# A change to a kernel

A Trainium2 kernel in raw Bass. Each change is traced through the code before it is run; then its result is given, and at the end why.

## The inputs

From the reference program:

~~~python
D_MODEL = 1024
BATCH = 1
SEQ = 128
DEPTH = 1
DEC_BATCH = 1
DEC_SEQ = 512
PAST_LEN = 256
GRID_W = 64
NA_HEADS = 8
HEAD_DIM = 64
NA_WIDTH = NA_HEADS * HEAD_DIM
WIN_ROWS = 8
WIN_COLS = 16
POOL_WINDOWS = (2, 4, 8, 16)
N_POOL_GROUPS = 4
POOL_GROUP_DIM = 128
POOL_WIDTH = N_POOL_GROUPS * POOL_GROUP_DIM
POOL_OUT_DIM = D_MODEL // N_POOL_GROUPS
N_EXPERTS = 16
CAPACITY_FACTOR = 2
D_EXPERT = 2752
N_MOD = 6
Q_BLOCK = 128
IN_WIDTH = 3 * NA_WIDTH + POOL_WIDTH + 2 * D_MODEL
EPS = 1e-6
NEG_INF = -1e30
kernel_name = "hybrid_na_pool_ecmoe_diffusion_step"
_drawn_inputs = setup_inputs
def setup_inputs(seed: int = 0) -> dict:
    key = jax.random.key(seed)
    ks = jax.random.split(key, 24)
    def nrm(k, shape, s):
        return jax.random.normal(k, shape, jnp.float32) * s
    return {
        'x_prompt': nrm(ks[0], (BATCH, SEQ, D_MODEL), 1.0),
        'x_sample': nrm(ks[1], (DEC_BATCH, DEC_SEQ, D_MODEL), 1.0),
        'cache_k': nrm(ks[2], (DEC_BATCH, DEPTH, PAST_LEN, NA_HEADS, HEAD_DIM), 1.0),
        'cache_v': nrm(ks[3], (DEC_BATCH, DEPTH, PAST_LEN, NA_HEADS, HEAD_DIM), 1.0),
        'c': nrm(ks[4], (DEC_BATCH, D_MODEL), 1.0),
        'c_ctx': nrm(ks[5], (D_MODEL,), 1.0),
        'norm1_g': 1.0 + nrm(ks[6], (DEPTH, D_MODEL), 0.02),
        'norm2_g': 1.0 + nrm(ks[7], (DEPTH, D_MODEL), 0.02),
        'w_ada': nrm(ks[8], (DEPTH, D_MODEL, N_MOD * D_MODEL), 0.5 * D_MODEL ** -0.5),
        'b_ada': nrm(ks[9], (DEPTH, N_MOD * D_MODEL), 0.02),
        'w_in': nrm(ks[10], (DEPTH, D_MODEL, IN_WIDTH), D_MODEL ** -0.5),
        'q_norm_g': 1.0 + nrm(ks[11], (DEPTH, HEAD_DIM), 0.02),
        'k_norm_g': 1.0 + nrm(ks[12], (DEPTH, HEAD_DIM), 0.02),
        'rpb': nrm(ks[13], (DEPTH, NA_HEADS, 2 * WIN_ROWS - 1, 2 * WIN_COLS - 1), 0.1),
        'w_att_proj': nrm(ks[14], (DEPTH, NA_WIDTH, D_MODEL), NA_WIDTH ** -0.5),
        'w_pool': nrm(ks[15], (DEPTH, N_POOL_GROUPS, POOL_GROUP_DIM, POOL_OUT_DIM), POOL_GROUP_DIM ** -0.5),
        'pool_scale': 1.0 + nrm(ks[16], (DEPTH, D_MODEL), 0.02),
        'w_out': nrm(ks[17], (DEPTH, D_MODEL, D_MODEL), D_MODEL ** -0.5),
        'w_router': nrm(ks[18], (DEPTH, D_MODEL, N_EXPERTS), D_MODEL ** -0.5),
        'w_gate_e': nrm(ks[19], (DEPTH, N_EXPERTS, D_MODEL, D_EXPERT), D_MODEL ** -0.5),
        'w_up_e': nrm(ks[20], (DEPTH, N_EXPERTS, D_MODEL, D_EXPERT), D_MODEL ** -0.5),
        'w_down_e': nrm(ks[21], (DEPTH, N_EXPERTS, D_EXPERT, D_MODEL), D_EXPERT ** -0.5),
    }
def setup_inputs(seed=0):
    import zlib
    import numpy as np
    out = dict(_drawn_inputs(seed))
    spreads = {}
    factors = {'cache_k': 5.817,
     'cache_v': 4.794,
     'norm1_g': 2.865,
     'norm2_g': 8.0,
     'q_norm_g': 8.0,
     'k_norm_g': 3.116,
     'rpb': 200.0,
     'pool_scale': 8.0}
    for name, (base, spread) in spreads.items():
        noise = np.random.default_rng([zlib.crc32(name.encode()), seed]).standard_normal(out[name].shape)
        drawn = base * np.exp(spread * noise) if base else spread * noise
        out[name] = __import__('jax').numpy.asarray(drawn.astype(out[name].dtype))
    for name, factor in factors.items():
        out[name] = (out[name] * factor).astype(out[name].dtype)
    return out
~~~

## The kernel

This version passes the check below. Parts that the changes do not touch are left out, as marked.

~~~python
from contextlib import ExitStack
import numpy as np
import concourse.bass as bass
from concourse import mybir
D = 1024
KD = D // 128
LAT, CTX = 512, 128
TOK = LAT + CTX
NT = TOK // 128
GRID_W, GRID_R = 64, 8
H, DH = 8, 64
PAST = 256
NE = 16
F = 2752
CAP_L, CAP_C = 2 * LAT // NE, 2 * CTX // NE
SLOTS = CAP_L + CAP_C
FC = 512
NCH = -(-F // FC)
NFB = -(-F // 128)
RING = 6
SLOT = KD * 512
PIECE = SLOT // 2
WBUF = 3
STREAM = 3
EPS = 1e-6
UNITS = 4 * H
WINDOW_BASE = (0, 8, 24, 32)
BIAS_VARIANT = (0, 1, 1, 2)
POOL_HALO = 8
ADA1 = [("ada", n) for n in range(4)]
QKV = [("in", 1), ("in", 0), ("in", 2)]
GATES = [("in", n) for n in range(3, 8)]
ADA2 = [("ada", n) for n in range(4, 12)]
TAIL = [("att", 0), ("out", 0), ("out", 1)]
CHUNKS = ADA1 + QKV + GATES + ADA2 + TAIL
C_QKV, C_GATES, C_ADA2, C_TAIL = 4, 7, 12, 20
USES = [len([i for i in range(len(CHUNKS)) if i % STREAM == s]) if s < STREAM else 0 for s in range(RING)]
def start(c):
    return 0 if c == 0 else F - (NCH - c) * FC
def width(c):
    return start(c + 1) - start(c) if c + 1 < NCH else FC
def fblocks(c):
    w = width(c)
    n = 128 if w % 128 == 0 else w // 2
    return [(f, n) for f in range(0, w, n)]
ORDER = [("gate", 0), ("up", 0)]
for _c in range(1, NCH):
    ORDER += [("gate", _c), ("up", _c), ("down", _c - 1)]
ORDER += [("down", NCH - 1)]
PIECES = []
for _j, (_kind, _c) in enumerate(ORDER):
    if _kind == "down":
        _n = len(fblocks(_c))
        PIECES += [(_j, _kind, _c, b, 2) for b in range(0, _n, 2)]
# ... lines 55 to 58 left out
NP = len(PIECES)
assert NP % WBUF == 0 and len(ORDER) % RING == 0
FIRST = {p[1:3]: min(i for i, q in enumerate(PIECES) if q[1:3] == p[1:3]) for p in PIECES}
LAST = {p[1:3]: max(i for i, q in enumerate(PIECES) if q[1:3] == p[1:3]) for p in PIECES}
SCALE_AT = 1
SCATTER_AT = 4
def step_kernel(nc, a, out):
    f32, f32r, u32 = mybir.dt.float32, mybir.dt.float32r, mybir.dt.uint32
    ALU = mybir.AluOpType
    ACT = mybir.ActivationFunctionType
    AX = mybir.AxisListType.X
    ds = bass.ds
    w_ada = a["w_ada"][0].rearrange("(k p) n -> p k n", p=128)
    w_in = a["w_in"][0].rearrange("(k p) n -> p k n", p=128)
# ... lines 73 to 80 left out
    NR = H * 15 * 31
    with ExitStack() as ctx:
        top = [-(-nc.sbuf_base // 64) * 64]
        def place(name, offset, shape, dt=f32):
            return nc.alloc_sbuf_tensor_at(name, shape, dt, offset=offset)
        def sb(name, shape, dt=f32):
            n = 4 * int(np.prod(shape[1:]))
            top[0] += -(-n // 32) * 32
            return place(name, top[0] - -(-n // 32) * 32, shape, dt)
        def sem(name):
            return ctx.enter_context(nc.semaphore(name))
        rpb_pad = nc.dram_tensor("rpb_pad", [1, NR + 32], f32, kind="Internal").ap()
        xn_rows = nc.dram_tensor("xn_rows", [TOK, D], f32, kind="Internal").ap()
# ... lines 94 to 100 left out
        gates = sb("gates", [SLOTS, NE + 1])
        places = sb("places", [SLOTS, NE + 2])
        places_int = sb("places_int", [SLOTS, NE + 2], u32)
        place_now = sb("place_now", [SLOTS, 1], u32)
# ... lines 105 to 115 left out
        x_rows = sb("x_rows", [SLOTS, D])
        xe_hi = sb("xe_hi", [128, KD, SLOTS], f32r)
        xe_lo = sb("xe_lo", [128, KD, SLOTS], f32r)
        hid = sb("hid", [SLOTS, 2, FC])
        hT_hi = sb("hT_hi", [128, 2, 4, SLOTS], f32r)
        hT_lo = sb("hT_lo", [128, 2, 4, SLOTS], f32r)
        y_f = sb("y_f", [128, D])
        y_hi = sb("y_hi", [SLOTS, D], f32r)
        y_lo = sb("y_lo", [SLOTS, D], f32r)
        back = sb("back", [SLOTS, TOK], f32r)
        iota = sb("iota", [SLOTS, TOK])
        gate2_row = sb("gate2_row", [SLOTS, D])
        assert max(top[0], end_of_mixer) <= nc.sbuf_usable_end
        slots = [ring[:, s * SLOT:(s + 1) * SLOT] for s in range(RING)]
        stream = [mixer[:, s * SLOT:(s + 1) * SLOT] for s in range(STREAM)]
        xe_f = y_f[:, 0:KD * SLOTS].rearrange("p (k s) -> p k s", s=SLOTS)
        def at(buf, start, *shape):
            n = 1
            for s in shape:
                n *= s
            v = buf[:, start:start + n]
            if len(shape) == 2:
                return v.rearrange("p (a b) -> p a b", b=shape[1])
            if len(shape) == 3:
                return v.rearrange("p (a b c) -> p a b c", b=shape[1], c=shape[2])
            return v
# ... lines 142 to 198 left out
        ps = ctx.enter_context(nc.psum_tensor("ps", [128, 8, 512], f32))
# ... lines 200 to 229 left out
        rows_saved = [sem("rows_saved0"), sem("rows_saved1")]
        gate2_ready, iota_loaded = sem("gate2_ready"), sem("iota_loaded")
        dve_step = sem("dve_step")
        hi_ready, lo_ready, pieces_used = sem("hi_ready"), sem("lo_ready"), sem("pieces_used")
        slots_refilled, gathers_begun = sem("slots_refilled"), sem("gathers_begun")
        place_ready, gathered, xe_turned = sem("place_ready"), sem("gathered"), sem("xe_turned")
        xe_scaled, xe_mod, xe_high, xe_ready = sem("xe_scaled"), sem("xe_mod"), sem("xe_high"), sem("xe_ready")
        silu_ready, h_done, h_turned = sem("silu_ready"), sem("h_done"), sem("h_turned")
        h_high, hT_ready = sem("h_high"), sem("hT_ready")
        y_scaled, y_high, y_ready = sem("y_scaled"), sem("y_high"), sem("y_ready")
        back_ready, scattered, added = sem("back_ready"), sem("scattered"), sem("added")
        block = ctx.enter_context(nc.Block())
        def chunk_read(i):
            if i < C_QKV:
                return mod_done, i + 1
            if i < C_GATES:
                return proj_done, NT * (i - C_QKV + 1)
            if i < C_ADA2:
                return gate_done, 4 * (i - C_GATES + 1)
            if i < C_TAIL:
                return mod_done, C_QKV + i - C_ADA2 + 1
            return (branches_done, KD) if i == C_TAIL else (out_done, NT)
        def chunk_slot(i):
            return stream[i % STREAM].rearrange("p (k n) -> p k n", n=512)
        def expert_dst(j):
            kind, c = ORDER[j]
            n = D if kind == "down" else width(c)
            blocks = len(fblocks(c)) if kind == "down" else KD
            return slots[j % RING][:, 0:blocks * n].rearrange("p (b n) -> p b n", n=n)
        def load_expert(eng, e, j, free_at=None):
            kind, c = ORDER[j]
            dst = expert_dst(j)
            if free_at is not None:
                eng.wait_ge(lo_ready, free_at)
                eng.sem_inc(slots_refilled, 1)
            if kind == "down":
                n = fblocks(c)[0][1]
                dst = dst[0:n]
                src = w_down[ds(e, 1), start(c):start(c) + width(c), :].rearrange("e (b p) n -> (e p) b n", p=n)
            else:
                w = w_gate if kind == "gate" else w_up
                src = w[ds(e, 1), :, :, start(c):start(c) + width(c)].rearrange("e p k f -> (e p) k f")
            eng.dma_start(dst, src).then_inc(slot_loaded[j % RING], 16)
        def arrived(e, j):
            return e * (16 * (len(ORDER) // RING)) + 16 * (USES[j % RING] + j // RING + 1)
        def piece_shape(p):
            j, kind, c, b0, nb = PIECES[p]
            return (fblocks(c)[0][1], nb * D) if kind == "down" else (128, nb * width(c))
        def piece(p):
            j, kind, c, b0, nb = PIECES[p]
            return expert_dst(j)[0:piece_shape(p)[0], b0:b0 + nb, :].rearrange("p b n -> p (b n)")
        def pieces_before(j):
            return len([p for p in PIECES if p[0] < j])
        @block.sync
        def _(sp):
            for r in range(GRID_R):
                sp.dma_start(x[r:128:GRID_R, 0:4, :], xs[r]).then_inc(x_loaded, 16)
            sp.dma_start(x[:, 4, :], a["x_prompt"][0]).then_inc(x_loaded, 16)
            for i, (kind, n) in enumerate(CHUNKS):
                if i >= STREAM:
                    sp.wait_ge(*chunk_read(i - STREAM))
                s = i % STREAM
                if kind == "att":
                    sp.dma_start(stream[s].rearrange("p (k n) -> p k n", n=D), w_att).then_inc(slot_loaded[s], 16)
                else:
                    w = {"ada": w_ada, "in": w_in, "out": w_out}[kind]
                    sp.dma_start(chunk_slot(i), w[:, :, n * 512:(n + 1) * 512]).then_inc(slot_loaded[s], 16)
                if i == 2:
                    sp.dma_start(k_past, a["cache_k"][0, 0].rearrange("(t p) h d -> p t (h d)", p=128)
                                 ).then_inc(past_loaded, 16)
                    sp.dma_start(v_past, a["cache_v"][0, 0].rearrange("(t p) h d -> p t (h d)", p=128)
                                 ).then_inc(past_loaded, 16)
                if i == C_QKV + 1:
                    sp.wait_ge(pad_written, 48)
                    for r in range(GRID_R):
                        for h in range(H):
                            src = bass.AP(rpb_pad.tensor, (h * 15 + 7 - r) * 31, [[1, 16], [31, GRID_R], [1, 48]])
                            sp.dma_start(rpb_wide[r:128:GRID_R, h], src).then_inc(wide_loaded, 16)
                if i == C_GATES + 1:
                    sp.wait_ge(bias_ready, 3)
                    sp.dma_start(w_pool, a["w_pool"][0].rearrange("g p n -> p g n")).then_inc(pool_loaded, 16)
            sp.wait_ge(gate_done, 20)
            sp.dma_start(w_router, a["w_router"][0].rearrange("(k p) n -> p k n", p=128)).then_inc(router_loaded, 16)
            sp.wait_ge(merged, KD)
            for j in (2, 3, 4, 5):
                load_expert(sp, 0, j)
            sp.wait_ge(out_done, NT)
            for j in (0, 1):
                load_expert(sp, 0, j)
            sp.wait_ge(best_ready, 1)
            sp.wait_ge(rows_saved[0], 16 * 3)
            sp.wait_ge(rows_saved[1], 16 * 2)
            sp.dma_start(iota[:, :], a["const_iota"]).then_inc(iota_loaded, 16)
            J = len(ORDER)
            with sp.Fori(0, NE - 1) as e:
                for j in range(RING, J + RING):
                    free_at = e * NP + pieces_before(j - RING + 1)
                    load_expert(sp, e + j // J, j % J, free_at)
            for j in range(RING, J):
                load_expert(sp, NE - 1, j, (NE - 1) * NP + pieces_before(j - RING + 1))
            sp.wait_ge(added, 1 + (NE + 1) * 2 * NT)
            for r in range(GRID_R):
                sp.dma_start(ys[r], x[r:128:GRID_R, 0:4, :]).then_inc(stored, 16)
            sp.dma_start(out["y_prompt"][0], x[:, 4, :]).then_inc(stored, 16)
            sp.wait_ge(stored, 16 * (GRID_R + 1 + 1))
            sp.wait_ge(kstate_stored, 16)
        @block.tensor
        def _(pe):
            mm, tr = nc.tensor.matmul, nc.tensor.transpose
            def chunk_arrived(i):
                pe.wait_ge(slot_loaded[i % STREAM], 16 * (i // STREAM + 1))
# ... lines 341 to 351 left out
            def modulation(i0, i1):
                for i in range(i0, i1):
                    chunk_arrived(i)
                    w = chunk_slot(i)
                    for b in range(4):
                        n = CHUNKS[i][1] * 4 + b
                        for k in range(KD):
                            last = mm(ps[:, 6, 2 * n:2 * n + 2], w[:, k, b * 128:(b + 1) * 128], condT[:, :, k],
                                      start=(k == 0), stop=(k == KD - 1))
                    last.then_inc(mod_done, 1)
# ... lines 362 to 400 left out
            NU = UNITS + 2
            for u in range(NU + 3):
# ... lines 403 to 427 left out
                if 2 <= u <= NU + 1:
                    m = u - 2
                    pe.wait_ge(probsT_ready, m + 1)
                    j = m // H
                    if m % H == 0 and j >= 2:
                        pe.wait_ge(att_scaled, j - 1)
                    if m < UNITS:
# ... lines 435 to 445 left out
                    last.then_inc(pv_done, 1)
                if u >= 3 and (u - 3) % H == H - 1 or u == NU + 2:
                    j = min((u - 3) // H, 4)
                    pe.wait_ge(att_scaled, j + 1)
# ... lines 450 to 535 left out
            def turn_gathered(e):
                pe.wait_ge(gathered, 16 * (e + 1))
                for d in range(KD):
                    last = tr(ps[:, d // 4 * 2, d % 4 * SLOTS:(d % 4 + 1) * SLOTS], x_rows[:, d * 128:(d + 1) * 128],
                              ident[0:SLOTS, 0:SLOTS])
                last.then_inc(xe_turned, 1)
            def turn_hidden(e, c):
                pe.wait_ge(h_done, e * NCH + c + 1)
                for b, (f, n) in enumerate(fblocks(c)):
                    last = tr(ps[0:n, 6, b * SLOTS:(b + 1) * SLOTS], hid[:, c % 2, f:f + n], ident[0:SLOTS, 0:SLOTS])
                last.then_inc(h_turned, 1)
            def scatter(e, i):
                pe.wait_ge(added, e * 2 * NT + i + 1)
                t, half = divmod(i, 2)
                for n, y in enumerate((y_hi, y_lo)):
                    last = mm(ps[:, 7, :], back[:, t * 128:(t + 1) * 128], y[:, half * 512:(half + 1) * 512],
                              start=(n == 0), stop=(n == 1))
                last.then_inc(scattered, 1)
            pe.wait_ge(gate2_ready, 1)
            turn_gathered(0)
            with pe.Fori(0, NE) as e:
                for p, (j, kind, c, b0, nb) in enumerate(PIECES):
                    hi, lo = w_hi[:, p % WBUF, :], w_lo[:, p % WBUF, :]
                    last_piece = p == LAST[kind, c]
                    if kind == "down":
                        if p == FIRST[kind, c]:
                            pe.wait_ge(hT_ready, e * NCH + c + 1)
                            if c == 0:
                                pe.wait_ge(y_scaled, e + 1)
                        kb = fblocks(c)[0][1]
                        first_of_all, last_of_all = c == 0 and b0 == 0, c == NCH - 1 and last_piece
                        pairs = [(hT_hi, hi), (hT_lo, hi)], [(hT_hi, lo)]
                        for part in range(2):
                            pe.wait_ge((hi_ready, lo_ready)[part], e * NP + p + 1)
                            for b in range(nb):
                                for half in range(2):
                                    for n, (h, w) in enumerate(pairs[part]):
                                        last = mm(ps[0:SLOTS, 4 + half, :], h[0:kb, c % 2, b0 + b, :],
                                                  w[0:kb, b * D + half * 512:b * D + (half + 1) * 512],
                                                  start=(first_of_all and part == 0 and b == 0 and n == 0),
                                                  stop=(last_of_all and part == 1 and b == nb - 1))
                    else:
                        bank, w0 = c % 2 + (2 if kind == "up" else 0), width(c)
                        if p == FIRST[kind, c]:
                            if c < 2:
                                pe.wait_ge(xe_ready, e + 1)
                            else:
                                pe.wait_ge(h_done, e * NCH + c - 1)
                        pairs = [(xe_hi, hi), (xe_lo, hi)], [(xe_hi, lo)]
                        for part in range(2):
                            pe.wait_ge((hi_ready, lo_ready)[part], e * NP + p + 1)
                            for b in range(nb):
                                for n, (h, w) in enumerate(pairs[part]):
                                    last = mm(ps[0:SLOTS, bank, 0:w0], h[:, b0 + b, :], w[:, b * w0:(b + 1) * w0],
                                              start=(b0 + b == 0 and part == 0 and n == 0),
                                              stop=(last_piece and part == 1 and b == nb - 1))
                    last.then_inc(pieces_used, 1)
                    if 0 <= p - SCATTER_AT < 2 * NT:
                        if p == SCATTER_AT:
                            pe.wait_ge(y_ready, e + 1)
                            pe.wait_ge(back_ready, e + 1)
                        scatter(e, p - SCATTER_AT)
                    if kind == "gate" and c >= 1 and last_piece:
                        turn_hidden(e, c - 1)
                    if (kind, c) == ("up", NCH - 1) and last_piece:
                        turn_gathered(e + 1)
                    if (kind, c) == ("down", NCH - 2) and last_piece:
                        turn_hidden(e, NCH - 1)
            pe.wait_ge(y_ready, NE + 1)
            pe.wait_ge(back_ready, NE + 1)
            for i in range(2 * NT):
                scatter(NE, i)
        @block.scalar
        def _(act):
            A = nc.scalar.activation
            pieces = [("c", 0), ("c_ctx", 8), ("norm1_g", 16), ("norm2_g", 24), ("pool_scale", 32), ("b_ada", 40)]
            for name, r in pieces:
                src = a[name] if name == "c_ctx" else a[name][0]
                act.dma_start(rows[r:r + src.shape[0] // 128, :], src.rearrange("(k p) -> k p", p=128)
                              ).then_inc(rows_loaded, 16)
            for i, name in enumerate(("q_norm_g", "k_norm_g")):
                for half in range(2):
                    act.dma_start(rows[88 + i:89 + i, half * DH:(half + 1) * DH], a[name]).then_inc(rows_loaded, 16)
            act.dma_start(keep[:, :], a["const_keep"]).then_inc(consts_loaded, 16)
            act.dma_start(misc[:, 4096:4544], a["const_mixer"]).then_inc(consts_loaded, 16)
            act.dma_start(kg_row, a["k_norm_g"].broadcast_to([128, DH])).then_inc(consts_loaded, 16)
            act.dma_start(rpb_pad[:, 16:16 + NR], rpb_flat).then_inc(pad_written, 16)
            act.dma_start(rpb_pad[:, 0:16], rpb_flat[:, 0:16]).then_inc(pad_written, 16)
            act.dma_start(rpb_pad[:, 16 + NR:32 + NR], rpb_flat[:, NR - 16:NR]).then_inc(pad_written, 16)
            act.wait_ge(x_loaded, 16 * (GRID_R + 1))
            for t in range(NT):
                A(xn[t % 2], x[:, t, :], ACT.Square, accum_out=ss1[:, t:t + 1]).then_inc(squared1, 1)
                act.wait_ge(squared1, t + 1)
            act.wait_ge(ms1_ready, 1)
            A(rs1, ss1, ACT.Sqrt).then_inc(root1, 1)
            act.wait_ge(vec_ready, 1)
            A(sigT, vecT[:, 0:2 * KD], ACT.Sigmoid).then_inc(cond_sig, 1)
            for t in range(NT):
                act.wait_ge(x_turned, t + 1)
                b = 2 * (t % 3)
                A(hT[:, :, t * 128:(t + 1) * 128].rearrange("p (a k) n -> p a k n", a=2),
                  ps[:, b:b + 2, :].rearrange("p a (k n) -> p a k n", n=128), ACT.Copy).then_inc(h_copied, 1)
            for t in range(2):
                act.wait_ge(past_turned, t + 1)
                A(kT[:, :, TOK + t * 128:TOK + (t + 1) * 128],
                  ps[:, 7 * t, :].rearrange("p (k n) -> p k n", n=128), ACT.Copy).then_inc(past_ready, 1)
            def turned_out(m):
                act.wait_ge(qk_turned, m + 1)
                dst = (kT, qT)[m // NT][:, :, m % NT * 128:(m % NT + 1) * 128]
                A(dst, ps[:, 4 + m % 2, :].rearrange("p (k n) -> p k n", n=128), ACT.Copy,
                  scale=gT[:, 0, 1 - m // NT:2 - m // NT]).then_inc(qkT_ready, 1)
            for i in range(3 * NT):
                act.wait_ge(proj_done, i + 1)
                if i < 2 * NT:
                    if i >= 2:
                        act.wait_ge(qk_ms, i - 1)
                    A(squares[i % 2], ps[:, i % 4, :], ACT.Square).then_inc(qk_squared, 1)
# ... lines 653 to 664 left out
            NU = UNITS + 2
# ... lines 666 to 697 left out
                    A(g[:, LAT:TOK], con, ACT.Sigmoid).then_inc(gate_copied, 1)
            for i in range(4):
                act.wait_ge(row_done, i + 1)
                A(gate1_row[:, i // 2, i % 2 * 512:(i % 2 + 1) * 512], ps[:, 7, :], ACT.Copy).then_inc(row_copied, 1)
            for t in range(NT):
                act.wait_ge(x2_ready, t + 1)
                A(square_junk, x[:, t, :], ACT.Square, accum_out=ss2[:, t:t + 1]).then_inc(squared2, 1)
                act.wait_ge(ms2_ready, t + 1)
                A(rs2[:, t:t + 1], ss2[:, t:t + 1], ACT.Sqrt).then_inc(root2, 1)
                act.wait_ge(xn2_ready, t + 1)
                act.dma_start(xn_rows[t * 128:(t + 1) * 128, :], xn2[t % 2]
                              ).then_inc(rows_saved[t % 2], 16)
            act.wait_ge(max2_ready, 1)
            A(aff, aff, ACT.Exp).then_inc(exp2_ready, 1)
            def high_columns(e):
                act.wait_ge(xe_mod, e + 1)
                A(xe_hi[:, :, :], xe_f, ACT.Copy).then_inc(xe_high, 1)
            def silu(e, c):
                act.wait_ge(pieces_used, WBUF + e * NP + LAST["gate", c] + 1)
                if c < 2:
                    act.wait_ge(h_turned, e * NCH + NCH)
                else:
                    act.wait_ge(h_turned, e * NCH + NCH + c - 1)
                A(hid[:, c % 2, 0:width(c)], ps[0:SLOTS, c % 2, 0:width(c)], ACT.Silu).then_inc(silu_ready, 1)
            def high_hidden(e, c):
                act.wait_ge(h_turned, e * NCH + NCH + c + 1)
                kb, nb = fblocks(c)[0][1], len(fblocks(c))
                A(hT_hi[0:kb, c % 2, 0:nb, :], ps[0:kb, 6, 0:nb * SLOTS].rearrange("p (b s) -> p b s", s=SLOTS),
                  ACT.Copy).then_inc(h_high, 1)
            def high_rows(e):
                act.wait_ge(y_scaled, e + 1)
                act.wait_ge(scattered, 2 * NT * (e + 1))
                A(y_hi[:, :], y_f[0:SLOTS, :], ACT.Copy).then_inc(y_high, 1)
            high_columns(0)
            with act.Fori(0, NE) as e:
                for p, (j, kind, c, b0, nb) in enumerate(PIECES):
                    if p == FIRST[kind, c]:
                        act.wait_ge(slot_loaded[j % RING], arrived(e, j))
                    act.wait_ge(pieces_used, e * NP + p + 1)
                    rows_, n = piece_shape(p)
                    A(w_hi[0:rows_, p % WBUF, 0:n], piece(p), ACT.Copy).then_inc(hi_ready, 1)
                    for cc in range(NCH):
                        if p == min(LAST["gate", cc] + 1, NP - 1):
                            silu(e, cc)
                        if cc < NCH - 1 and p == LAST["up", cc + 1]:
                            high_hidden(e, cc)
                    if p == SCALE_AT + 1:
                        high_rows(e)
                    if p == FIRST["down", NCH - 2] + 1:
                        high_columns(e + 1)
                high_hidden(e, NCH - 1)
            high_rows(NE)
        @block.vector
        def _(dve):
            V = nc.vector
            steps = [0]
            def then(ins):
                steps[0] += 1
                ins.then_inc(dve_step, 1)
                dve.wait_ge(dve_step, steps[0])
            dve.wait_ge(squared1, NT)
            V.tensor_scalar(ss1, ss1, 1.0 / D, EPS, ALU.mult, ALU.add).then_inc(ms1_ready, 1)
            dve.wait_ge(root1, 1)
            then(V.reciprocal(rs1, rs1))
            for t in range(NT):
                if t >= 2:
                    dve.wait_ge(x_turned, t - 1)
                V.tensor_scalar(xn[t % 2], x[:, t, :], rs1[:, t:t + 1], None, ALU.mult).then_inc(x_normed, 1)
                if t == 0:
                    dve.wait_ge(vec_done, 1)
                    V.tensor_copy(vecT[:, :], ps[:, 7, 0:90]).then_inc(vec_ready, 1)
                    dve.wait_ge(vec_ready, 1)
                    V.tensor_scalar(gT[:, 0, 0:1], vecT[:, 88:89], DH ** -0.5, None, ALU.mult)
                    V.tensor_copy(gT[:, 0, 1:2], vecT[:, 89:90])
                if t == 1:
                    dve.wait_ge(cond_sig, 1)
                    V.tensor_tensor(condT.rearrange("p a k -> p (a k)"), sigT, vecT[:, 0:2 * KD], ALU.mult
                                    ).then_inc(cond_ready, 1)
            b_ada = vecT[:, 40:88]
            dve.wait_ge(mod_done, C_QKV)
            then(V.tensor_tensor(modT[:, 0:16, :], ps[:, 6, 0:32].rearrange("p (n c) -> p n c", c=2),
                                 b_ada[:, 0:16].unsqueeze(2).broadcast_to([128, 16, 2]), ALU.add))
            then(V.scalar_tensor_tensor(scale1[:, :, :], modT[:, 8:16, :], 1.0,
                                        vecT[:, 16:24].unsqueeze(2).broadcast_to([128, 8, 2]), ALU.add, ALU.mult))
            dve.wait_ge(h_copied, NT)
            for k in range(KD):
                V.tensor_scalar(hT[:, k, 0:LAT], hT[:, k, 0:LAT], scale1[:, k, 0:1], modT[:, k, 0:1], ALU.mult, ALU.add)
                V.tensor_scalar(hT[:, k, LAT:TOK], hT[:, k, LAT:TOK], scale1[:, k, 1:2], modT[:, k, 1:2],
                                ALU.mult, ALU.add).then_inc(h_ready, 1)
            for i in range(2 * NT):
                dve.wait_ge(qk_squared, i + 1)
                then(V.tensor_reduce(ss_qk[i % 2], squares[i % 2].rearrange("p (h d) -> p h d", d=DH), AX, ALU.add))
                V.tensor_scalar(ss_qk[i % 2], ss_qk[i % 2], 1.0 / DH, EPS, ALU.mult, ALU.add).then_inc(qk_ms, 1)
                dve.wait_ge(qk_root, i + 1)
                then(V.reciprocal(rs_qk[i % 2], rs_qk[i % 2]))
                if i >= 2:
                    dve.wait_ge(qk_turned, i - 1)
                V.tensor_tensor(normed[i % 2].rearrange("p (h d) -> p h d", d=DH),
                                ps[:, i % 4, :].rearrange("p (h d) -> p h d", d=DH),
                                rs_qk[i % 2].unsqueeze(2).broadcast_to([128, H, DH]), ALU.mult).then_inc(qk_normed, 1)
                if i == NT - 1:
# ... lines 799 to 801 left out
            NU = UNITS + 2
            dve.wait_ge(bias_ready, 3)
            def finish_tile(j):
                dve.wait_ge(pv_done, min(H * (j + 1), NU))
                sums = expsum[:, j * H:(j + 1) * H]
                then(V.reciprocal(inv_sum, sums))
                if j == 0:
                    dve.wait_ge(kstate_stored, 16)
                if j >= 2:
                    dve.wait_ge(att_turned, j - 1)
                V.tensor_tensor(att[j % 2].rearrange("p (h d) -> p h d", d=DH),
                                ps[:, 5 + j % 2, :].rearrange("p (h d) -> p h d", d=DH),
                                inv_sum.unsqueeze(2).broadcast_to([128, H, DH]), ALU.mult).then_inc(att_scaled, 1)
            def copy_turned(j):
                dve.wait_ge(att_turned, j + 1)
                V.tensor_copy(attT[:, :, j * 128:(j + 1) * 128],
                              ps[:, 7, :].rearrange("p (k n) -> p k n", n=128)).then_inc(attT_ready, 1)
            for u in range(NU):
# ... lines 820 to 826 left out
                else:
                    V.tensor_reduce(negmax_c[:, u - UNITS:H:2], s.rearrange("p (h n) -> p h n", n=128), AX, ALU.max,
                                    negate=True).then_inc(max_ready, 1)
                if u >= 10 and u % H == 2 and u < NU - 1:
                    finish_tile(u // H - 1)
                if u >= 12 and u % H == 5:
                    copy_turned(u // H - 1)
            finish_tile(3)
# ... lines 835 to 839 left out
            for g in range(4):
                dve.wait_ge(gate_copied, 2 * (g + 1))
                for u_set, L, order in ((u_lat, LAT, True), (u_ctx, CTX, False)):
# ... lines 843 to 858 left out
                    else:
                        dst, fi, ui = pooledT[:, g, LAT:TOK], f[:, c:c + L], u[:, c:c + L]
                    V.scalar_tensor_tensor(dst, fi, 1.0 / (2 << g), ui, ALU.mult, ALU.subtract).then_inc(pooled_ready, 1)
                    dve.wait_ge(pooled_ready, 2 * g + (1 if order else 2))
            dve.wait_ge(mod_done, C_QKV + len(ADA2))
# ... lines 864 to 883 left out
            for t in range(NT):
# ... lines 885 to 894 left out
                if t >= 2:
                    dve.wait_ge(rows_saved[t % 2], 16 * (t // 2))
                V.tensor_scalar(xn2[t % 2], x[:, t, :], rs2[:, t:t + 1], None, ALU.mult).then_inc(xn2_ready, 1)
                dve.wait_ge(xn2_turned, t + 1)
                if t:
# ... lines 900 to 908 left out
            then(V.tensor_reduce(rmax, logits, AX, ALU.max))
            V.tensor_tensor(aff, logits, rmax.unsqueeze(2).broadcast_to([128, NT, NE]), ALU.subtract
                            ).then_inc(max2_ready, 1)
            dve.wait_ge(exp2_ready, 1)
# ... lines 913 to 922 left out
                for n in range(s0, s0 + cap, 8):
                    then(V.max(best[:, n:n + 8], src))
                    V.max_index(found[:, n:n + 8], best[:, n:n + 8], src)
                    then(V.match_replace(dst, best[:, n:n + 8], src, -1.0))
                    src = dst
            lat = found[:, 0:CAP_L]
            then(V.tensor_scalar(found_col[:, 0:CAP_L], lat, GRID_W - 1, 3, ALU.bitwise_and, ALU.logical_shift_left))
            then(V.tensor_scalar(lat, lat, 6, None, ALU.logical_shift_right))
            then(V.tensor_tensor(lat, lat, found_col[:, 0:CAP_L], ALU.bitwise_or))
            then(V.tensor_copy(best_place, found))
            V.tensor_scalar(best_place[:, CAP_L:SLOTS], best_place[:, CAP_L:SLOTS], float(LAT), None, ALU.add
                            ).then_inc(best_ready, 1)
            for i in range(4):
                if i:
                    dve.wait_ge(row_done, 4 + i)
                cols = modT[:, 40 + i // 2 * 4:44 + i // 2 * 4, i % 2:i % 2 + 1]
                V.tensor_tensor(diag, ident.unsqueeze(1).broadcast_to([128, 4, 128]),
                                cols.broadcast_to([128, 4, 128]), ALU.mult).then_inc(diag_ready, 1)
                if i == 0:
                    dve.wait_ge(best_turned, 1)
                    V.memset(gates[:, 0:1], 0.0)
                    V.memset(places[:, NE:NE + 2], 0.0)
                    V.tensor_copy(gates[:, 1:NE + 1], ps[0:SLOTS, 5, 0:NE])
                    then(V.tensor_copy(places[:, 0:NE], ps[0:SLOTS, 5, NE:2 * NE]))
                    then(V.tensor_copy(places_int[:, :], places[:, :]))
                    V.tensor_copy(place_now[:, :], places_int[:, 0:1]).then_inc(place_ready, 1)
            dve.wait_ge(row_done, 8)
            dve.wait_ge(rows_saved[0], 16 * 3)
            dve.wait_ge(rows_saved[1], 16 * 2)
            V.tensor_copy(gate2_row[:, :].rearrange("p (a n) -> p a n", a=2), ps[0:SLOTS, 0:2, :]
                          ).then_inc(gate2_ready, 1)
            V.memset(ps[0:SLOTS, 4:6, :], 0.0).then_inc(pieces_used, WBUF)
            V.memset(back[:, :].bitcast(f32), 0.0).then_inc(back_ready, 1)
            dve.sem_inc(scattered, 2 * NT)
            dve.sem_inc(added, 1)
            dve.sem_inc(h_turned, NCH)
            def fit_columns(e):
                dve.wait_ge(xe_turned, e + 1)
                X = ps[:, 0:3:2, 0:4 * SLOTS].rearrange("p a (k s) -> p a k s", s=SLOTS)
                xe4 = xe_f.rearrange("p (a k) s -> p a k s", a=2)
                for s, (o, m) in enumerate(((0, CAP_L), (CAP_L, CAP_C))):
                    last = V.tensor_tensor(xe4[:, :, :, o:o + m], X[:, :, :, o:o + m],
                                           scale2[:, :, s:s + 1].rearrange("p (a k) o -> p a k o", a=2)
                                           .broadcast_to([128, 2, 4, m]), ALU.mult)
                last.then_inc(xe_scaled, 1)
                dve.wait_ge(xe_scaled, e + 1)
                for s, (o, m) in enumerate(((0, CAP_L), (CAP_L, CAP_C))):
                    last = V.tensor_tensor(xe_f[:, :, o:o + m], xe_f[:, :, o:o + m],
                                           modT[:, 24:32, s:s + 1].broadcast_to([128, 8, m]), ALU.add)
                last.then_inc(xe_mod, 1)
            def low_columns(e):
                dve.wait_ge(xe_high, e + 1)
                V.tensor_tensor(xe_lo[:, :, :], xe_f, xe_hi[:, :, :].bitcast(f32), ALU.subtract).then_inc(xe_ready, 1)
            def hidden(e, c):
                dve.wait_ge(pieces_used, WBUF + e * NP + LAST["up", c] + 1)
                dve.wait_ge(silu_ready, e * NCH + c + 1)
                h = hid[:, c % 2, 0:width(c)]
                V.tensor_tensor(h, h, ps[0:SLOTS, 2 + c % 2, 0:width(c)], ALU.mult).then_inc(h_done, 1)
            def low_hidden(e, c):
                dve.wait_ge(h_high, e * NCH + c + 1)
                kb, nb = fblocks(c)[0][1], len(fblocks(c))
                V.tensor_tensor(hT_lo[0:kb, c % 2, 0:nb, :],
                                ps[0:kb, 6, 0:nb * SLOTS].rearrange("p (b s) -> p b s", s=SLOTS),
                                hT_hi[0:kb, c % 2, 0:nb, :].bitcast(f32), ALU.subtract).then_inc(hT_ready, 1)
            def scale_rows(e):
                dve.wait_ge(pieces_used, WBUF + e * NP)
                dve.wait_ge(xe_ready, e + 1)
                V.scalar_tensor_tensor(y_f[0:SLOTS, :].rearrange("p (a n) -> p a n", a=2), ps[0:SLOTS, 4:6, :],
                                       gates[:, ds(e, 1)], gate2_row[:, :].rearrange("p (a n) -> p a n", a=2),
                                       ALU.mult, ALU.mult).then_inc(y_scaled, 1)
            def low_rows(e):
                dve.wait_ge(y_high, e + 1)
                V.tensor_tensor(y_lo[:, :], y_f[0:SLOTS, :], y_hi[:, :].bitcast(f32), ALU.subtract
                                ).then_inc(y_ready, 1)
            def add_back(e, i):
                dve.wait_ge(scattered, 2 * NT + e * 2 * NT + i + 1)
                t, half = divmod(i, 2)
                xt = x[:, t, half * 512:(half + 1) * 512]
                V.tensor_tensor(xt, xt, ps[:, 7, :], ALU.add).then_inc(added, 1)
            fit_columns(0)
            low_columns(0)
            dve.wait_ge(gathered, 16)
            V.tensor_copy(place_now[:, :], places_int[:, 1:2]).then_inc(place_ready, 1)
            dve.wait_ge(iota_loaded, 16)
            with dve.Fori(0, NE) as e:
                for p, (j, kind, c, b0, nb) in enumerate(PIECES):
                    rows_, n = piece_shape(p)
                    dve.wait_ge(hi_ready, e * NP + p + 1)
                    V.tensor_tensor(w_lo[0:rows_, p % WBUF, 0:n], piece(p), w_hi[0:rows_, p % WBUF, 0:n].bitcast(f32),
                                    ALU.subtract).then_inc(lo_ready, 1)
                    if p == SCALE_AT:
                        scale_rows(e)
                    if p == SCALE_AT + 1:
                        low_rows(e)
                    if 0 <= p - SCATTER_AT - 1 < 2 * NT:
                        add_back(e, p - SCATTER_AT - 1)
                    for cc in range(NCH):
                        if p == LAST["up", cc] + 1:
                            hidden(e, cc)
                        if cc < NCH - 1 and p == LAST["up", cc + 1]:
                            low_hidden(e, cc)
                    if p == SCATTER_AT + 2 * NT + 2:
                        V.tensor_scalar(back[:, :], iota[:, :], places[:, ds(e, 1)], None, ALU.is_equal
                                        ).then_inc(back_ready, 1)
                        dve.wait_ge(gathered, 16 * (e + 2))
                        V.tensor_copy(place_now[:, :], places_int[:, ds(e + 2, 1)]).then_inc(place_ready, 1)
                    if p == FIRST["down", NCH - 2]:
                        fit_columns(e + 1)
                    if p == FIRST["down", NCH - 2] + 1:
                        low_columns(e + 1)
                low_hidden(e, NCH - 1)
            scale_rows(NE)
            low_rows(NE)
            for i in range(2 * NT):
                add_back(NE, i)
        @block.gpsimd
        def _(pool):
            pool.wait_ge(wide_loaded, 16 * GRID_R * H)
            pool.wait_ge(consts_loaded, 48)
            for v in range(3):
                for h in range(H):
                    last = nc.gpsimd.tensor_tensor(
                        bias[:, v * H + h], rpb_wide[:, h, :, 8 * v:32 + 8 * v][:, :, ::-1].rearrange("p r c -> p c r"),
                        mask[:, v, :].unsqueeze(2).broadcast_to([128, 32, GRID_R]), ALU.add)
                last.then_inc(bias_ready, 1)
            pool.wait_ge(rows_saved[0], 16 * 3)
            pool.wait_ge(rows_saved[1], 16 * 2)
            def gather(e):
                pool.wait_ge(place_ready, e + 1)
                pool.sem_inc(gathers_begun, 1)
                nc.gpsimd.indirect_dma_start(
                    out=x_rows[:, :], out_offset=None, in_=xn_rows,
                    in_offset=bass.IndirectOffsetOnAxis(ap=place_now[:, 0:1], axis=0)).then_inc(gathered, 16)
            gather(0)
            with pool.Fori(0, NE) as e:
                pool.wait_ge(xe_turned, e + 1)
                gather(e + 1)
def _constants():
    keep = np.eye(128, dtype=np.float32)
    mixer = np.zeros((128, 448), np.float32)
    for v, (j, base) in enumerate(((0, 0), (1, 8), (3, 32))):
        qc = 16 * j + np.arange(128)[:, None] // 8
        kc = base + np.arange(32)[None, :]
        start = np.clip(qc - 8, 0, 48)
        mixer[:, v * 32:(v + 1) * 32] = np.where((kc >= start) & (kc < start + 16), 0.0, -1e30)
    fix = np.ones((4, 2, 8), np.float64)
    for g in range(4):
        w = 2 << g
        for i in range(8):
            fix[g, 0, i] = w / (i + w - w // 2 - max(i - w // 2, 0))
            fix[g, 1, i] = w / (min(i - 8 + w - w // 2, 0) - (i - 8 - w // 2))
    mixer[:, 96:160] = fix.reshape(1, 64)
    mixer[:, 160:288] = 1.0
    mixer[:, 288:288 + CAP_L] = 1.0
    mixer[:, 288 + SLOTS + CAP_L:288 + 2 * SLOTS] = 1.0
    iota = np.tile(np.arange(TOK, dtype=np.float32), (SLOTS, 1))
    return {"const_keep": keep, "const_mixer": mixer, "const_iota": iota}
_OUTS = {"y_prompt": (1, CTX, D), "y_sample": (1, LAT, D), "state_k": (CTX, H * DH), "state_v": (CTX, H * DH)}
def kernel(**inputs):
    import concourse.bacc as bacc
    from concourse.bass_utils import run_bass_kernel_spmd
    nc = bacc.Bacc("TRN2", target_bir_lowering=False, num_devices=1)
    arrays, a, out = {}, {}, {}
    inputs = {**inputs, "rpb": np.asarray(inputs["rpb"])[..., ::-1]}
    for name, v in {**inputs, **_constants()}.items():
        v = np.ascontiguousarray(v)
        arrays[f"in_{name}"] = v
        a[name] = nc.dram_tensor(f"in_{name}", v.shape, mybir.dt.from_np(v.dtype), kind="ExternalInput").ap()
    for name, shape in _OUTS.items():
        out[name] = nc.dram_tensor(f"out_{name}", shape, mybir.dt.float32, kind="ExternalOutput").ap()
    step_kernel(nc, a, out)
    r = run_bass_kernel_spmd(nc, [arrays], core_ids=[0]).results[0]
    state = (1, 1, CTX, H, DH)
    return (r["out_y_prompt"], r["out_y_sample"], r["out_state_k"].reshape(state), r["out_state_v"].reshape(state))
~~~

## The check

Each version is built for the chip and then run in the instruction-level simulator with its race detector on. The run must end, and the outputs must be finite and agree with the reference within bounds. A version can fail by a data race, a semaphore race, a deadlock, NaN or inf, wrong values, a read of memory that it has not written, or a refusal by the build. The simulator fills memory that was never written with NaN and refuses most reads of bytes that still belong to an earlier tile.

## Change 1, to the kernel above

~~~diff
--- before.py
+++ after.py
@@ -599,7 +599,7 @@
                         turn_hidden(e, c - 1)
                     if (kind, c) == ("up", NCH - 1) and last_piece:
                         turn_gathered(e + 1)
-                    if (kind, c) == ("down", NCH - 2) and last_piece:
+                    if p == FIRST["down", NCH - 2]:
                         turn_hidden(e, NCH - 1)
             pe.wait_ge(y_ready, NE + 1)
             pe.wait_ge(back_ready, NE + 1)
@@ -745,7 +745,8 @@
                         high_rows(e)
                     if p == FIRST["down", NCH - 2] + 1:
                         high_columns(e + 1)
-                high_hidden(e, NCH - 1)
+                    if p == FIRST["down", NCH - 1]:
+                        high_hidden(e, NCH - 1)
             high_rows(NE)
         @block.vector
         def _(dve):
@@ -970,9 +971,6 @@
                     last = V.tensor_tensor(xe_f[:, :, o:o + m], xe_f[:, :, o:o + m],
                                            modT[:, 24:32, s:s + 1].broadcast_to([128, 8, m]), ALU.add)
                 last.then_inc(xe_mod, 1)
-            def low_columns(e):
-                dve.wait_ge(xe_high, e + 1)
-                V.tensor_tensor(xe_lo[:, :, :], xe_f, xe_hi[:, :, :].bitcast(f32), ALU.subtract).then_inc(xe_ready, 1)
             def hidden(e, c):
                 dve.wait_ge(pieces_used, WBUF + e * NP + LAST["up", c] + 1)
                 dve.wait_ge(silu_ready, e * NCH + c + 1)
@@ -990,20 +988,14 @@
                 V.scalar_tensor_tensor(y_f[0:SLOTS, :].rearrange("p (a n) -> p a n", a=2), ps[0:SLOTS, 4:6, :],
                                        gates[:, ds(e, 1)], gate2_row[:, :].rearrange("p (a n) -> p a n", a=2),
                                        ALU.mult, ALU.mult).then_inc(y_scaled, 1)
-            def low_rows(e):
-                dve.wait_ge(y_high, e + 1)
-                V.tensor_tensor(y_lo[:, :], y_f[0:SLOTS, :], y_hi[:, :].bitcast(f32), ALU.subtract
-                                ).then_inc(y_ready, 1)
             def add_back(e, i):
                 dve.wait_ge(scattered, 2 * NT + e * 2 * NT + i + 1)
                 t, half = divmod(i, 2)
                 xt = x[:, t, half * 512:(half + 1) * 512]
                 V.tensor_tensor(xt, xt, ps[:, 7, :], ALU.add).then_inc(added, 1)
             fit_columns(0)
-            low_columns(0)
             dve.wait_ge(gathered, 16)
             V.tensor_copy(place_now[:, :], places_int[:, 1:2]).then_inc(place_ready, 1)
-            dve.wait_ge(iota_loaded, 16)
             with dve.Fori(0, NE) as e:
                 for p, (j, kind, c, b0, nb) in enumerate(PIECES):
                     rows_, n = piece_shape(p)
@@ -1012,8 +1004,6 @@
                                     ALU.subtract).then_inc(lo_ready, 1)
                     if p == SCALE_AT:
                         scale_rows(e)
-                    if p == SCALE_AT + 1:
-                        low_rows(e)
                     if 0 <= p - SCATTER_AT - 1 < 2 * NT:
                         add_back(e, p - SCATTER_AT - 1)
                     for cc in range(NCH):
@@ -1022,17 +1012,13 @@
                         if cc < NCH - 1 and p == LAST["up", cc + 1]:
                             low_hidden(e, cc)
                     if p == SCATTER_AT + 2 * NT + 2:
-                        V.tensor_scalar(back[:, :], iota[:, :], places[:, ds(e, 1)], None, ALU.is_equal
-                                        ).then_inc(back_ready, 1)
                         dve.wait_ge(gathered, 16 * (e + 2))
                         V.tensor_copy(place_now[:, :], places_int[:, ds(e + 2, 1)]).then_inc(place_ready, 1)
                     if p == FIRST["down", NCH - 2]:
                         fit_columns(e + 1)
-                    if p == FIRST["down", NCH - 2] + 1:
-                        low_columns(e + 1)
-                low_hidden(e, NCH - 1)
+                    if p == FIRST["down", NCH - 1]:
+                        low_hidden(e, NCH - 1)
             scale_rows(NE)
-            low_rows(NE)
             for i in range(2 * NT):
                 add_back(NE, i)
         @block.gpsimd
@@ -1045,6 +1031,8 @@
                         bias[:, v * H + h], rpb_wide[:, h, :, 8 * v:32 + 8 * v][:, :, ::-1].rearrange("p r c -> p c r"),
                         mask[:, v, :].unsqueeze(2).broadcast_to([128, 32, GRID_R]), ALU.add)
                 last.then_inc(bias_ready, 1)
+            G = nc.gpsimd
+            pool.wait_ge(iota_loaded, 16)
             pool.wait_ge(rows_saved[0], 16 * 3)
             pool.wait_ge(rows_saved[1], 16 * 2)
             def gather(e):
@@ -1053,10 +1041,23 @@
                 nc.gpsimd.indirect_dma_start(
                     out=x_rows[:, :], out_offset=None, in_=xn_rows,
                     in_offset=bass.IndirectOffsetOnAxis(ap=place_now[:, 0:1], axis=0)).then_inc(gathered, 16)
+            def low_columns(e):
+                pool.wait_ge(xe_high, e + 1)
+                G.tensor_tensor(xe_lo[:, :, :], xe_f, xe_hi[:, :, :].bitcast(f32), ALU.subtract).then_inc(xe_ready, 1)
+            def low_rows(e):
+                pool.wait_ge(y_high, e + 1)
+                G.tensor_tensor(y_lo[:, :], y_f[0:SLOTS, :], y_hi[:, :].bitcast(f32), ALU.subtract
+                                ).then_inc(y_ready, 1)
             gather(0)
             with pool.Fori(0, NE) as e:
                 pool.wait_ge(xe_turned, e + 1)
                 gather(e + 1)
+                low_columns(e)
+                low_rows(e)
+                pool.wait_ge(scattered, 2 * NT * (e + 2))
+                G.tensor_scalar(back[:, :], iota[:, :], places[:, ds(e, 1)], None, ALU.is_equal
+                                ).then_inc(back_ready, 1)
+            low_rows(NE)
 def _constants():
     keep = np.eye(128, dtype=np.float32)
     mixer = np.zeros((128, 448), np.float32)
~~~

### Trace

**Step 1. The diff.**
- PE: `turn_hidden(e, NCH - 1)` moves from the last piece of ("down", 4) to its first; it writes bank 6, reads `hid`, waits on `h_done`, increments `h_turned`.
- Scalar: `high_hidden(e, NCH - 1)` moves from after the piece loop to the first piece of ("down", 5).
- Vector: `low_columns` and `low_rows` are removed with all their calls: `low_columns(0)`, the two in the loop, `low_rows(NE)`.
- Vector: the `iota_loaded` wait and the `back` build are removed; `low_hidden(e, 5)` moves to the first piece of ("down", 5).
- Pool: gains an `iota_loaded` wait, `low_columns(e)`, `low_rows(e)`, a wait on `scattered`, the `back` build, and `low_rows(NE)` after the loop.

**Step 2. Piece numbers.** NCH = 6, with widths 192, 512, 512, 512, 512, 512. Lines 55 to 58 are left out, but a half slot is `PIECE` = 2048 floats, so a 512-wide gate or up would take two pieces and a 192-wide one a single piece (1536). That gives gate0 0, up0 1, gate1 2-3, up1 4-5, down0 6, and so on to gate5 25-26, up5 27-28, down4 29-30, down5 31-32. NP = 33, divisible by WBUF = 3 as the assert needs.

**Step 3. Does the earlier `turn_hidden(e, 5)` overwrite bank 6 too soon?** The previous tenant is chunk 4, turned at p = 26 and read by `high_hidden(e, 4)` and `low_hidden(e, 4)` at p = 28. At p = 29 PE executes `pe.wait_ge(hT_ready, e * NCH + c + 1)` with c = 4, so `low_hidden(e, 4)` has finished, and it had itself waited on `h_high`. Both readers are finished before the transpose.

**Step 4. Can the moved hidden calls block?** At p = 29 PE waits for `h_done` 6e+6. Vector gives it in `hidden(e, 5)` at p = LAST["up", 5] + 1 = 29, after `lo_ready` for piece 29; that needs piece 28 used and `silu(e, 5)`, which Scalar issued at p = 27. Scalar at p = 31 first writes the high part of piece 31 (needs piece 28 used), then waits on `h_turned` 6e+12, which PE gives at p = 29. Vector at p = 31 follows `h_high`. PE at p = 31 waits `hT_ready` 6e+6, now available. Slot 1 of `hT_hi` and `hT_lo` was last read by down3 at p = 23-24; the Trainium skill's TensorE page says matmuls complete in program order, so `h_turned` covers those reads. This group is consistent.

**Step 5. `low_columns(e)` on Pool: are its bytes free and written?** It reads `xe_f` and `xe_hi` after `xe_high` e+1, which Scalar increments after `xe_mod`. It writes `xe_lo`, last read by PE up to p = 28 of trip e-1; Pool has waited on `xe_turned` e+1, incremented by `turn_gathered(e)` after those matmuls. `xe_f` lies in `y_f`, columns 0 to 639. `scale_rows(e)` overwrites it only after `dve.wait_ge(xe_ready, e + 1)`. That wait is the guard, and the diff leaves it in place.

**Step 6. `low_rows(e)` on Pool.** It waits `y_high` e+1, behind Scalar's `scattered` 10(e+1), so old reads of `y_lo` are over. Does `fit_columns(e + 1)` at p = 29 overwrite `y_f` while Pool reads it? Vector waits there on `xe_turned` e+2, given at p = 28 by PE, which had waited `y_ready` e+1 at p = 4. The chain Pool, PE, Vector orders it.

**Step 7. The `back` build on Pool.** `scattered` starts at 10. Trip e of PE adds 10, so `scattered` 10(e+2) means 20 for e = 0, all of scatter(0) done; the old contents are free. `back_ready` becomes e+2, and PE's next need is `back_ready` e+2 at p = 4 of trip e+1. `iota` is covered by the new wait on `iota_loaded`, and SP issues that load after `best_ready`, which does not depend on the gathers. `places` is written by Vector before `place_ready`. All operands are in SBUF, so the rule that GpSimd cannot touch PSUM is kept. Each core's inputs are in its own partitions, and Vector or Scalar wrote them behind waits.

**Step 8. Pool loop order.** Trip 0: `xe_turned` 1, then gather(1) needs `place_ready` 2, which Vector gives before its loop once gather(0) lands. Then `xe_high` 1, `y_high` 1, `scattered` 20. Trip 1: `xe_turned` 2 comes at p = 28 of PE trip 0; gather(2) needs `place_ready` 3, given at p = 16 of Vector trip 0 after `gathered` 32. Hmm-free reading of a middle trip e = 8 gives the same: `xe_turned` 9 at p = 28 of PE trip 7, `place_ready` 10 at p = 16 of Vector trip 7, `xe_ready` 9 for gate0 of PE trip 8. The steady state advances.

**Step 9. The count of `xe_ready` at the end.** Before the change, Vector made `low_columns(0)` plus `low_columns(e + 1)` for e = 0 to 15: 17 increments. Now Pool makes `low_columns(e)` for e = 0 to 15: 16 increments. After its loop Pool has only `low_rows(NE)`. Who still needs 17? PE waits `xe_ready` e+1 with e at most 15, so at most 16. The remaining waiter is `scale_rows(NE)` on Vector: `dve.wait_ge(xe_ready, e + 1)` with e = 16, that is 17. The line lies between two hunks and is unchanged, and no other printed line increments `xe_ready`.

**Step 10. Following it.** Vector finishes trip 15: `fit_columns(16)` at p = 29 gets `xe_turned` 17 from PE, and Scalar's `high_columns(16)` raises `xe_high` to 17, but no engine consumes that. `scale_rows(16)` then passes `pieces_used` 3 + 16·33 and stops at `xe_ready` 17, held at 16. `y_scaled` stays at 16, so Scalar's `high_rows(16)` stops, `y_high` stays at 16 and Pool's `low_rows(16)` stops; PE stops at `y_ready` 17, and SP at `added` 1 + 17·10. No engine left can raise `xe_ready`.

**Step 11. Forecast.** The moved hidden turn and the Pool operations look ordered in every trip. The missing seventeenth `low_columns` is reached on every schedule, as the only unsatisfiable wait found. The version is expected to run all sixteen experts and then hang in the tail, with Vector at `xe_ready` and the other engines behind it. A refusal of a Pool operand, for which nothing printed gives a reason, is the smaller possibility.

Verdict before the run: it deadlocks (chance of passing: 3 in 100).

### Result

The version deadlocked.

~~~text
DeadlockException: Deadlock detected!
simulate(): machine quiescent with 17 timeline(s) still parked — deadlock:
  core 0 I-2940: parked on SemWait { wait: SyncWait { sync_type: semaphore, id: 199, ant_name: Some("y_ready"), wait_mode: sem_ge_imm, wait_value: Some(17), wait_reg: None }, receive_overhead_ns: 12 }
  core 0 I-3644: parked on SemWait { wait: SyncWait { sync_type: semaphore, id: 197, ant_name: Some("y_scaled"), wait_mode: sem_ge_imm, wait_value: Some(17), wait_reg: None }, receive_overhead_ns: 4 }
  core 0 I-404: parked on SemWait { wait: SyncWait { sync_type: semaphore, id: 202, ant_name: Some("added"), wait_mode: sem_ge_imm, wait_value: Some(171), wait_reg: None }, receive_overhead_ns: 0 }
  core 0 I-4556: parked on SemWait { wait: SyncWait { sync_type: semaphore, id: 191, ant_name: Some("xe_ready"), wait_mode: sem_ge_imm, wait_value: Some(17), wait_reg: None }, receive_overhead_ns: 7 }
[cut]
~~~

## Trying a fix

Step 9 found this fault: I-4556 parks on `xe_ready` 17, Vector's `scale_rows(NE)`, while Pool supplies 16. `y_scaled` 17, `y_ready` 17 and `added` 171 park behind it; the list is cut. Pool must make `low_columns(NE)` before `low_rows(NE)`.

~~~diff
--- before.py
+++ after.py
@@ -1058,4 +1058,5 @@
                 G.tensor_scalar(back[:, :], iota[:, :], places[:, ds(e, 1)], None, ALU.is_equal
                                 ).then_inc(back_ready, 1)
+            low_columns(NE)
             low_rows(NE)
 def _constants():
~~~

Scalar raises `xe_high` to 17 in trip 15, so Pool's added call can run and raise `xe_ready` to 17. Its write of `xe_lo` follows PE's last reads through `xe_turned`, `xe_mod` and `xe_high`. It precedes `low_rows(NE)`, so no cycle forms. The remaining counts, `y_ready` 17 and `back_ready` 17, match. The risk left is a race or value fault that the deadlock hid; none is found in the printed lines. Chance of passing: 92 in 100.

The patched version passed the check.

The run confirms that the added call frees the tail and the check finds no race or value fault behind it; the patched version was not run on a chip. It cures the fault with one call and keeps on Pool every block that the change moved there. No PE trip reads the last `xe_lo`, so "must" in the try is too strong: a tail `scale_rows(NE)` waiting on `xe_high` 17 instead is another way, untested.

## Why change 1 failed

The rule comes from the code: a `wait_ge` passes only when the increments reach its value. In the passing kernel the last Vector trip's `low_columns(e + 1)` supplied the final increment. In the patched version the `xe_ready` wait has work to do in the tail too: it keeps `scale_rows(NE)` from overwriting `xe_f` while Pool's `low_columns(NE)` still reads it. A chip would hang too, because no line of the failing version can supply the missing increment; not run.

The trace in hindsight. The last sentence of step 7 is wrong for `iota`, which is written by SP's DMA, behind the `iota_loaded` wait that the step itself names, and not by Vector or Scalar. Step 9 decided it, and the patched version's pass bears out its count. Step 10's followers agree with the printed waits on `y_scaled`, `y_ready` and `added`; its claim about Pool at `y_high` is not among the lines shown. Step 2 rests partly on left-out lines and says so; its 33 pieces recount, and the verdict does not depend on them. The first result settles step 11's doubt about a refusal, since the build went through. The pass also supports the conclusions of steps 3 to 8, as the moved hidden calls and the Pool operations stand in the patched version unchanged.

To carry over. When a block that increments a semaphore is moved or its loop index shifts, recount all increments of that semaphore, those before and after the loop included, against the largest value any remaining wait asks for.
